# A change to a kernel

A Trainium2 kernel in Tile for eight cores. Each change is traced through the code before it is run; then its result is given, and at the end why.

## The inputs

From the reference program:

~~~python
D_MODEL = 1024
BATCH = 1
SEQ = 512
DEPTH = 2
CHUNK = 64
Q_BLOCK = 128
HEAD_DIM = 64
FOX_HEADS = 4
SB_HEADS = 4
SWA_HEADS = 8
SWA_KV_HEADS = 1
SWA_GROUP = SWA_HEADS // SWA_KV_HEADS
SWA_WINDOW = 128
WINDOW_CHUNKS = SWA_WINDOW // CHUNK
D_MIX = (FOX_HEADS + SB_HEADS + SWA_HEADS) * HEAD_DIM
FOX_W = FOX_HEADS * HEAD_DIM
SB_W = SB_HEADS * HEAD_DIM
SWA_W = SWA_HEADS * HEAD_DIM
SWA_KV_W = SWA_KV_HEADS * HEAD_DIM
IN_SPLITS = (FOX_W, FOX_W, FOX_W, FOX_HEADS, SB_W, SB_W, SB_W, SWA_W, SWA_KV_W, SWA_KV_W)
IN_COLS = sum(IN_SPLITS)
D_FF = 4 * D_MODEL
NUM_BUCKETS = 32
MAX_DISTANCE = 128
EPS = 1e-6
kernel_name = "hymba_style_fox_stickbreak_swa_sink_block"
_drawn_inputs = setup_float32
def setup_float32(seed: int = 0) -> dict:
    key = jax.random.key(0)
    ks = jax.random.split(key, 16)
    f32 = jnp.float32
    def gain(k, shape):
        return 1.0 + 0.02 * jax.random.normal(k, shape, f32)
    return {
        "x": jax.random.normal(ks[0], (BATCH, SEQ, D_MODEL), f32),
        "attn_norm_g": gain(ks[1], (DEPTH, D_MODEL)),
        "w_in": jax.random.normal(ks[2], (DEPTH, D_MODEL, IN_COLS), f32) * D_MODEL ** -0.5,
        "b_forget": jax.random.uniform(ks[3], (DEPTH, FOX_HEADS), f32, minval=1.0, maxval=4.0),
        "fox_q_norm_g": gain(ks[4], (DEPTH, HEAD_DIM)),
        "fox_k_norm_g": gain(ks[5], (DEPTH, HEAD_DIM)),
        "swa_q_norm_g": gain(ks[6], (DEPTH, HEAD_DIM)),
        "swa_k_norm_g": gain(ks[7], (DEPTH, HEAD_DIM)),
        "swa_sinks": 0.5 * jax.random.normal(ks[8], (DEPTH, SWA_HEADS), f32),
        "rel_bias": 0.5 * jax.random.normal(ks[9], (NUM_BUCKETS, SWA_HEADS), f32),
        "group_norm_g": gain(ks[10], (DEPTH, D_MIX)),
        "w_out": jax.random.normal(ks[11], (DEPTH, D_MIX, D_MODEL), f32) * D_MIX ** -0.5,
        "mlp_norm_g": gain(ks[12], (DEPTH, D_MODEL)),
        "w_up": jax.random.normal(ks[13], (DEPTH, D_MODEL, D_FF), f32) * D_MODEL ** -0.5,
        "w_down": jax.random.normal(ks[14], (DEPTH, D_FF, D_MODEL), f32) * D_FF ** -0.5,
    }
def setup_float32(seed=0):
    import zlib
    import numpy as np
    out = dict(_drawn_inputs(seed))
    spreads = {}
    factors = {'fox_q_norm_g': 8.0,
     'fox_k_norm_g': 7.959,
     'swa_q_norm_g': 5.359,
     'swa_k_norm_g': 5.168,
     'swa_sinks': 64.0,
     'group_norm_g': 3.053,
     'mlp_norm_g': 2.999}
    for name, (base, spread) in spreads.items():
        noise = np.random.default_rng([zlib.crc32(name.encode()), seed]).standard_normal(out[name].shape)
        drawn = base * np.exp(spread * noise) if base else spread * noise
        out[name] = jnp.asarray(drawn.astype(out[name].dtype))
    for name, factor in factors.items():
        out[name] = (out[name] * factor).astype(out[name].dtype)
    return out
def setup_inputs():
    return {k: jnp.asarray(v).astype(jnp.bfloat16) for k, v in setup_float32(0).items()}
~~~

## The kernel

This version passes the check below. Lines that stand in the diff are not repeated here, as marked.

~~~python
import math
import numpy as np
import ml_dtypes
import concourse.bass as bass
from concourse import mybir
AF = mybir.ActivationFunctionType
ALU = mybir.AluOpType
AX = mybir.AxisListType
BF = mybir.dt.bfloat16
HF = mybir.dt.float16
F32 = mybir.dt.float32
GROUPS = [list(range(8))]
NEG = -1e30
EPS = 1e-6
L = 2
def input_shard_spec():
    ax = ("core_a", "core_b", "hbm")
    return {"w_up": (None, None, ax), "w_down": (None, ax, None)}
def _bucket(rel):
    half, max_exact = 16, 8
    side = np.where(rel > 0, half, 0)
    n = np.abs(rel)
    n_large = np.maximum(n, max_exact).astype(np.float32)
    large = max_exact + (
        np.log(n_large / np.float32(max_exact)).astype(np.float32)
        / np.float32(math.log(128 / max_exact))
        * np.float32(half - max_exact)
    ).astype(np.int32)
    large = np.minimum(large, half - 1)
    return side + np.where(n < max_exact, n, large)
def _consts():
    p = np.arange(128)[:, None]
# ... lines 33 to 38 stand in the diff
    c["masks"] = np.where(p >= f, NEG, 0.0)
    c["ntri"] = np.where(p >= f, -1.0, 0.0)
    c["nones"] = -np.ones((128, 128))
    c["ones"] = np.ones((128, 128))
# ... lines 43 to 63 stand in the diff
    cf = np.zeros((2, 128, 5), np.float32)
    cf[:, :, 0] = EPS
    cf[1, :64, 0] = 1.0
    cf[:, :, 1] = 1.0
    cf[1, :64, 1] = 0.0
# ... lines 69 to 85 stand in the diff
    with (
        tc.sbuf_pool(name="sb", bufs=1) as sb,
        tc.sbuf_pool(name="wk", bufs=1) as wk,
        tc.sbuf_pool(name="bigp", bufs=4) as bigp,
        tc.psum_pool(name="ps", bufs=8) as pp,
    ):
        nc.scalar.preload_act_table_set("natural_log_exp_and_others")
        def ps(name, dt=F32):
            n = 512 if dt == F32 else 1024
            return pp.tile([128, n], dt, tag="b", name=name)
        def big8(name, shape):
            t = bigp.tile([128, 4096], HF, tag="big8", name=name)
            a = t[0:shape[0], :]
            if len(shape) == 3:
                return a.rearrange("p (a b) -> p a b", a=shape[1])
            return a.rearrange("p (a b c) -> p a b c", a=shape[1], b=shape[2])
        mm = nc.tensor.matmul
# ... lines 103 to 116 stand in the diff
        WU = [sb.tile([128, 8, 512], BF, name=f"w_u{l}") for l in range(L)]
# ... lines 118 to 195 stand in the diff
        nc.gpsimd.memset(VT[:], 1.0)
        nc.gpsimd.memset(VE[:], 1.0)
        nc.gpsimd.memset(ES[:], 0.0)
# ... lines 199 to 259 stand in the diff
            mm(zr[:, 128:512], anti, bc(BR[:, 1:2, :], [128, 3, 128]), start=False, stop=False, skip_group_check=True)
            for c in range(8):
                j, o = c // 2, c % 2
                ks = 64 * (c - 1)
                lo = 64 if c == 0 else 0
                mm(zr[64 * o:64 * o + 64, 128 * j + lo:128 * j + 128], QT[64:128, 64 * c:64 * c + 64],
                   KT[64:128, ks + lo:ks + 128], start=False, stop=True, skip_group_check=True)
            return zr
        def swa_max(l, zr):
            mx = wk.tile([128, 4], F32, name="mx")
            nc.vector.tensor_reduce(mx[:], zr[:].rearrange("p (j k) -> p j k", j=4), AX.X, ALU.max)
            nm = wk.tile([128, 4], BF, name="nm")
            nc.vector.tensor_scalar(nm[:], mx[:], skf[:, 0, l:l + 1], -1.0, ALU.max, ALU.mult)
            es = wk.tile([128, 4], F32, name="es")
            act(es[:], nm[:], AF.Exp, bias=skf[:, 0, l:l + 1])
            nc.vector.tensor_copy(ES[:, :, 0:64], bc(es[:].unsqueeze(2), [128, 4, 64]))
            return nm
        def swa_exp(l, QT, KT, nm):
            zt = ps("zt")
            mm(zt[:, 0:128], anti, BT[:, 0:2, :], start=True, stop=False, skip_group_check=True)
            mm(zt[:, 128:512], anti, bc(BT[:, 2:4, :].unsqueeze(1), [128, 3, 2, 64]), start=False, stop=False, skip_group_check=True)
            for j in range(4):
                mm(zt[:, 128 * j:128 * j + 128], bc(nm[:, j:j + 1], [128, 128]), ident, start=False, stop=False, skip_group_check=True)
            for c in range(8):
                q = QT[64:128, 64 * c:64 * c + 64]
                o = zt[:, 64 * c:64 * c + 64]
                if c % 2:
                    mm(o, KT[64:128, 64 * (c - 1):64 * (c + 1)], q, start=False, stop=True, skip_group_check=True)
                else:
                    mm(zt[0:64, 64 * c:64 * c + 64], KT[64:128, 64 * c:64 * c + 64], q, start=False, stop=True, skip_group_check=True)
                    if c:
                        mm(zt[64:128, 64 * c:64 * c + 64], KT[64:128, 64 * (c - 1):64 * c], q, start=False, stop=True, skip_group_check=True)
            pT = wk.tile([128, 512], HF, name="pTs")
            act(pT[:], zt[:], AF.Exp)
            return pT
        def swa_av(l, pT, msg):
            po = ps("pos")
            for j in range(4):
# ... lines 298 to 304 stand in the diff
            act(rc[64:128, :], rc[64:128, :], AF.Exp, scale=-1.0)
            tt(msg[64:128, :], po[64:128, :], rc[64:128, :], ALU.mult)
        def fox(l, QT, KT, ff, msg):
            f1 = wk.tile([128, 4], F32, name="f1")
            nc.vector.tensor_scalar(f1[:], ff[:], skf[:, 1, l:l + 1], -1.0, ALU.add, ALU.mult)
            f2 = wk.tile([128, 4], F32, name="f2")
            nc.vector.tensor_scalar(f2[:], f1[:], 30.0, None, ALU.min)
            act(f2[:], f2[:], AF.Exp)
            act(f2[:], f2[:], AF.Ln, bias=1.0)
            nlf = wk.tile([128, 4], F32, name="nlf")
            tt(nlf[:], f1[:], f2[:], ALU.max)
            nh = wk.tile([128, 2, 4], BF, name="nh")
            nc.vector.tensor_copy(nh[:, 0, :], nlf[:])
            tt(nh[:, 1, :], nlf[:], nh[:, 0, :], ALU.subtract)
            pc = ps("pc")
            mm(pc[:, 0:4], cpre[:, 0:128], nh[:, 0, :], start=True, stop=False, skip_group_check=True)
            mm(pc[:, 0:4], cpre[:, 0:128], nh[:, 1, :], start=False, stop=False, skip_group_check=True)
            for i in range(3):
                for h in range(2):
                    mm(pc[:, i + 1:4], ones, bc(nh[:, h, i:i + 1], [128, 3 - i]), start=False, stop=(i == 2 and h == 1), skip_group_check=True)
            ncum = wk.tile([128, 4], F32, name="ncum")
            nc.vector.tensor_copy(ncum[:], pc[:, 0:4])
            zr = swa_rows(l, QT, KT)
            nm_s = swa_max(l, zr)
            mp = wk.tile([128, 4], F32, name="mp")
            for j in range(4):
                n = 128 * (j + 1)
                z = ps("zrow")
                first = True
                for i in range(j + 1):
                    for h in range(2):
                        mm(z[:, 128 * i:n], bc(nh[:, h, i:i + 1], [128, 128]), cpre[:, 0:n - 128 * i], start=first, stop=False, skip_group_check=True)
                        first = False
                mm(z[:, 128 * j:n], ident, cst("masku"), start=False, stop=False, skip_group_check=True)
                mm(z[:, 0:n], QT[0:64, 128 * j:n], KT[0:64, 0:n], start=False, stop=True, skip_group_check=True)
                nc.vector.tensor_reduce(mp[:, j:j + 1], z[:, 0:n], AX.X, ALU.max)
            pTs = swa_exp(l, QT, KT, nm_s)
            nm = wk.tile([128, 4], BF, name="nmf")
            nc.vector.tensor_scalar(nm[:], mp[:], -1.0, None, ALU.mult)
            pTf = []
            for kb in range(4):
                n = 512 - 128 * kb
                z = ps("zT")
                mm(z[:, 0:128], ident, cst("maskt"), start=True, stop=False, skip_group_check=True)
                for j in range(kb, 4):
                    mm(z[:, 128 * (j - kb):128 * (j - kb) + 128], bc(nm[:, j:j + 1], [128, 128]), ident, start=False, stop=False, skip_group_check=True)
                mm(z[:, 0:n], KT[0:64, 128 * kb:128 * kb + 128], QT[0:64, 128 * kb:512], start=False, stop=True, skip_group_check=True)
                p = wk.tile([128, 512], HF, name=f"pT{kb}")
                act(p[:, 0:n], z[:, 0:n], AF.Exp, bias=ncum[:, kb:kb + 1])
                pTf.append(p)
# ... lines 355 to 361 stand in the diff
            tt(msg[0:64, :], po[0:64, :], rc[0:64, :], ALU.mult)
        def stick(l, QT, KT, ff, msg):
            zs, ls = [], []
            for kb in range(4):
                n = 512 - 128 * kb
                z = ps("zT")
                mm(z[:, 0:n], KT[0:64, 128 * kb:128 * kb + 128], QT[0:64, 128 * kb:512], start=True, stop=False, skip_group_check=True)
                mm(z[:, 0:128], ident, cst("masks"), start=False, stop=True, skip_group_check=True)
                a = wk.tile([128, 512], F32, name=f"az{kb}")
                nc.vector.tensor_scalar(a[:, 0:n], z[:, 0:n], 30.0, None, ALU.min)
                act(a[:, 0:n], a[:, 0:n], AF.Exp)
                act(a[:, 0:n], a[:, 0:n], AF.Ln, bias=1.0)
                lt = wk.tile([128, 512], HF, name=f"lt{kb}")
                stt(lt[:, 0:n], z[:, 0:n], 60000.0, a[:, 0:n], ALU.min, ALU.max)
                zs.append(z)
                ls.append(lt)
            zr = swa_rows(l, QT, KT)
            nm_s = swa_max(l, zr)
            pTs = swa_exp(l, QT, KT, nm_s)
            ats = [None] * 4
            for kb in (3, 2, 1, 0):
                n = 512 - 128 * kb
                z = zs[kb]
                for jb in range(kb, 4):
                    m = 512 - 128 * jb
                    mm(z[:, n - m:n], cst("ntri") if jb == kb else cst("nones"), ls[jb][:, 0:m], start=False, stop=(jb == 3), skip_group_check=True)
                p = wk.tile([128, 512], HF, name=f"pT{kb}")
                act(p[:, 0:n], z[:, 0:n], AF.Exp)
                ats[kb] = p
# ... lines 391 to 459 stand in the diff
            with cmp.Else():
                stick(l, QT, KT, ff, msg)
            oR = sb.tile([128, 8, 64], HF, name=f"oR{l}")
            with tc.collective(replica_groups=GROUPS, shared_outs=[oR[:]], sems=1) as cc:
                inc = cc.remote_dma_broadcast_einops(
                    oR[:], msg[:].rearrange("p (s f) -> p s f", s=8), remote_sem=cc.sems[0], rearrange="R p S f -> S p R f")
                cc.wait_inc(cc.sems[0], inc, acquire=[oR[:]])
            sq = wk.tile([128, 8, 64], BF, name="sqo")
            act(sq[:], oR[:], AF.Square)
            og = wk.tile([128, 8, 64], HF, name="og")
            tt(og[:], oR[:], bc(gcol[:, 32 + 8 * l:40 + 8 * l].unsqueeze(2), [128, 8, 64]), ALU.mult)
            pgn = ps("pgn")
            for i in range(4):
                mm(pgn[:, 0:128], cst("mfull"), sq[:, i::4, :], start=(i == 0), stop=False, skip_group_check=True)
            for i in range(4):
                mm(pgn[:, 0:64], cst("mswa"), sq[:, 4 + i, :], start=False, stop=False, skip_group_check=True)
                mm(pgn[:, 64:128], cst("mswa"), sq[:, i, :], start=False, stop=(i == 3), skip_group_check=True)
            Tg = wk.tile([128, 2, 64], F32, name="Tg")
            act(Tg[:].rearrange("p a f -> p (a f)"), pgn[:, 0:128], AF.Ln, bias=epsc)
            act(Tg[:], Tg[:], AF.Exp, scale=-0.5)
            mix = wk.tile([128, 2, 4, 64], HF, name="mix")
            tt(mix[:], og[:].rearrange("p (a r) f -> p a r f", a=2), bc(Tg[:].unsqueeze(2), [128, 2, 4, 64]), ALU.mult)
            mixf = mix[:].rearrange("p a r f -> p (a r) f")
            xm = sb.tile([128, 8, 64], F32, name=f"xm{l}")
            xg = sb.tile([128, 8, 64], HF, name=f"xg{l}")
            hM = big8(f"hM{l}", [128, 8, 8, 64])
            with tc.collective(replica_groups=GROUPS, shared_outs=[hM], sems=4) as cc:
                for p in range(4):
                    px = ps("px")
                    for c in (2 * p, 2 * p + 1):
                        for R in range(8):
                            mm(px[:, 64 * (c % 2):64 * (c % 2) + 64], WO[l][:, R, 128 * c:128 * c + 128], mixf[:, R, :],
# ... lines 492 to 502 stand in the diff
            stt(a2[:], al[:], 256.0, al[:], ALU.mult, ALU.mult)
# ... lines 504 to 511 stand in the diff
                    mm(pU[f][:], WU[l][:, k, 128 * f:128 * f + 128], hM[:, k], start=(k == 0), stop=(k == 7))
            U = []
            for f in range(4):
                u = wk.tile([128, 512], HF, name=f"u{f}")
                act(u[:], pU[f][:], AF.Relu, scale=1.0 / 16)
                tt(u[:], u[:], u[:], ALU.mult)
                U.append(u)
            D = big8(f"D{l}", [128, 8, 8, 64])
            DR = big8(f"DR{l}", [128, 8, 8, 64])
            xn = sb.tile([128, 8, 64], F32, name=f"xn{l}")
            last = l == L - 1
            if not last:
                hN = big8(f"hN{l}", [128, 8, 8, 64])
                sG = sb.tile([128, 8, 64], F32, name=f"sG{l}")
                xgn = sb.tile([128, 8, 64], HF, name=f"xgn{l}")
                shared = [DR, hN, sG[:]]
                nsem = 9
            else:
                yT = sb.tile([128, 8, 64], BF, name="yT")
                yrow = sb.tile([64, 4, 256], BF, name="yrow")
                yp = [bigp.tile([128, 4096], BF, tag="big8", name=f"yall{p}")[0:64, :].rearrange("p (a b c) -> p a b c", a=2, b=8) for p in range(2)]
# ... lines 533 to 542 stand in the diff
                        for f in range(4):
                            mm(pD[:], WD[l][:, f, 128 * c:128 * c + 128], U[f][:], start=(f == 0), stop=(f == 3))
                        dst = D[:, c].rearrange("p s f -> p (s f)")
                        if c % 2 == 0:
                            act(dst, pD[:], AF.Copy)
                        else:
# ... lines 549 to 555 stand in the diff
                        mm(pR[:, 0:128], ident, DR[:, s, R, :], start=(R == 0), stop=(R == 7))
                    t = wk.tile([128, 2, 64], F32, name="t")
# ... lines 558 to 570 stand in the diff
                        for c in range(2):
                            nc.tensor.transpose(py[0:64, 128 * c:128 * c + 128], yT[:, 2 * p + c, :], ident)
# ... lines 573 to 591 stand in the diff
                    nc.sync.dma_start(
                        out=out[0, :, 256 * p:256 * p + 256].rearrange("(r p) d -> p r d", p=64), in_=yall[p])
~~~

## The check

Each version is built for the chip and then run in the instruction-level simulator with its race detector on. The run must end, and the outputs must be finite and agree with the reference within bounds. A version can fail by a data race, a semaphore race, a deadlock, NaN or inf, wrong values, a read of memory that it has not written, or a refusal by the build. The simulator fills memory that was never written with NaN and refuses most reads of bytes that still belong to an earlier tile. Tile gives a tile its slot at its first write; tiles of one tag take their slots in the order in which the code first writes them, while other ready work may be reordered; a deadlock over slots is found when the kernel is built. The race detector takes semaphore waits and drains, with what follows from them, as order. Queue order serves between TensorE's matmuls and transposes, except in the row-tile case below; on another engine it does not order a compute instruction's write after an earlier compute instruction's read, whatever the distance. It also counts as data races, when nothing orders them, two engines on one PSUM bank and 32-partition quadrant, reads included; two matmuls from different row tiles of one tiling mode into one bank and quadrant; and two Pool instructions in which different Q7 cores both read or both write the same 16 partitions, the cores being counted from each operand's start partition. A wait on an engine's compute instruction covers its earlier compute instructions. Most reads of SBUF or PSUM bytes last written under another tensor's name are refused, padding included.

## Change 1, to the kernel above

~~~diff
--- before.py
+++ after.py
@@ -33,6 +33,7 @@
     f = np.arange(128)[None, :]
     c = {}
     c["ident"] = (p == f) * 1.0
+    c["mean"] = np.full((128, 128), 1 / 1024)
     c["anti"] = (p + f == 127) * 1.0
     c["masku"] = np.where(f > p, NEG, 0.0)
     c["maskt"] = np.where(p > f, NEG, 0.0)
@@ -43,21 +44,19 @@
     c["cpre"] = (np.arange(128)[:, None] <= np.arange(512)[None, :]) * 1.0
     c["mfull"] = np.where((p < 64) & (f < 64), 1 / 256, np.where((p >= 64) & (f >= 64), 1 / 512, 0.0))
     c["mswa"] = np.where((p >= 64) & (f >= 64), 1 / 512, 0.0)
-    c["mean"] = np.full((128, 128), 1 / 1024)
     rel = np.arange(192) - 127
     b = _bucket(rel)
     e = np.zeros((128, 384))
     for i in range(191):
         e[b[i], i] = 1.0
         e[b[190 - i], 192 + i] = 1.0
-    c["onehot"] = e
     offs, mats, o = {}, [], 0
     for k, v in c.items():
         offs[k] = (o, v.shape[1])
         o += v.shape[1]
         mats.append(v)
     big = np.concatenate(mats, axis=1).astype(ml_dtypes.bfloat16)
-    idh = ((p == f) * 1.0).astype(np.float16)
+    oneh = e[0:32].astype(ml_dtypes.bfloat16)
     blk = np.where((p < 64) & (f < 64), 1 / 64, 0.0) + np.where((p >= 64) & (f >= 64), 1 / 64, 0.0)
     low = np.where((p >= 64) & (f >= 64), 1 / 64, 0.0)
     mn = np.stack([blk, low]).astype(ml_dtypes.bfloat16)
@@ -69,17 +68,17 @@
     cf[:, :, 2] = 1.0 - cf[:, :, 1]
     cf[:, :, 3] = EPS
     cf[:, :, 4] = cf[:, :, 0] / 256.0
-    return big, offs, mn, cf, idh
+    return big, offs, mn, cf, oneh
 def kernel(tc, ins, outs):
     nc = tc.nc
     pid = nc.partition_id()
     is_sb = pid >= 4
     out = outs[0]
-    big, offs, mn_np, cf_np, idh_np = _consts()
+    big, offs, mn_np, cf_np, oneh_np = _consts()
     cbig_d = nc.inline_tensor(big, name="cbig")
     cmn_d = nc.inline_tensor(mn_np, name="cmn")
     cf_d = nc.inline_tensor(cf_np, name="cf")
-    idh_d = nc.inline_tensor(idh_np, name="idh")
+    oneh_d = nc.inline_tensor(oneh_np, name="oneh")
     tab_d = nc.dram_tensor("tab", [8, 2, 192], BF, kind="Internal")
     def bc(ap, shape):
         return ap.to_broadcast(shape)
@@ -103,14 +102,14 @@
         act = nc.scalar.activation
         tt = nc.vector.tensor_tensor
         stt = nc.vector.scalar_tensor_tensor
-        xt = [sb.tile([128, 1024], BF, name=f"xt{j}") for j in range(4)]
         cb = sb.tile([128, big.shape[1]], BF, name="cb")
         cfm = sb.tile([128, 5], F32, name="cfm")
-        idh = sb.tile([128, 128], HF, name="idh_s")
+        oneh = sb.tile([32, 384], BF, name="oneh_s")
         cmn = sb.tile([128, 128], BF, name="cmn_s")
         xo = sb.tile([64, 1024], BF, name="xo")
         rel = sb.tile([32, 8], BF, name="rel")
-        G = sb.tile([52, 128], BF, name="grow")
+        G = sb.tile([48, 128], BF, name="grow")
+        G2 = sb.tile([4, 128], BF, name="grow2")
         sk = sb.tile([128, 2, 2], BF, name="sk")
         W = [sb.tile([128, 8, 385], BF, name=f"w_in{l}") for l in range(L)]
         WO = [sb.tile([128, 8, 1024], BF, name=f"w_o{l}") for l in range(L)]
@@ -118,78 +117,116 @@
         WD = [sb.tile([128, 4, 1024], BF, name=f"w_d{l}") for l in range(L)]
         base = pid * 64 + is_sb * 516
         hd4 = pid % 4
-        def load_w_in(l, eng):
+        def load_w_in(l):
             src = ins["w_in"][l]
+            r = []
             for dst, off, n in (
                 (0, base, 64), (64, pid * 64 + 1540, 64), (128, base + 256, 64),
-                (192, 2052, 64), (256, base + 512, 64), (320, 2116, 64), (384, hd4 + 768, 1),
+                (192, 2052, 128), (320, base + 512, 64), (384, hd4 + 768, 1),
             ):
                 sl = src[:, bass.ds(off, n)] if not isinstance(off, int) else src[:, off:off + n]
-                eng.dma_start(out=W[l][:, :, dst:dst + n], in_=sl.rearrange("(k p) c -> p k c", p=128))
-        nc.sync.dma_start(out=xt[0][:], in_=ins["x"][0, 0:128, :])
-        nc.sync.dma_start(out=cb[:], in_=cbig_d[:, :])
-        nc.sync.dma_start(out=idh[:], in_=idh_d[:, :])
-        nc.sync.dma_start(out=xt[1][:], in_=ins["x"][0, 128:256, :])
-        nc.sync.dma_start(out=rel[:], in_=ins["rel_bias"][:, :])
-        a_n = ins["attn_norm_g"]
-        nc.sync.dma_start(out=G[0:16, :], in_=a_n.rearrange("l (c p) -> (l c) p", p=128))
-        nc.sync.dma_start(out=G[16:32, :], in_=ins["mlp_norm_g"].rearrange("l (c p) -> (l c) p", p=128))
-        for l in range(L):
-            nc.sync.dma_start(
-                out=G[32 + 8 * l:40 + 8 * l, :].rearrange("r (t p) -> r t p", t=2),
-                in_=ins["group_norm_g"][l].rearrange("(t r p) -> r t p", t=2, p=64))
+                r.append(nc.sync.dma_start(out=W[l][:, :, dst:dst + n], in_=sl.rearrange("(k p) c -> p k c", p=128)))
+            return r
+        nc.sync.dma_start(out=xo[:], in_=ins["x"][0, bass.ds(pid * 64, 64), :])
+        nc.scalar.dma_start(out=G[0:16, :], in_=ins["attn_norm_g"].rearrange("l (c p) -> (l c) p", p=128))
+        nc.sync.dma_start(out=cb[:, 0:256], in_=cbig_d[:, 0:256])
+        nc.scalar.dma_start(out=rel[:], in_=ins["rel_bias"][:, :])
+        nc.scalar.dma_start(out=oneh[:], in_=oneh_d[:, :])
+        load_w_in(0)
+        nc.sync.dma_start(out=cmn[:], in_=cmn_d[bass.ds(is_sb, 1)].rearrange("a p c -> (a p) c"))
+        nc.sync.dma_start(out=cfm[:], in_=cf_d[bass.ds(is_sb, 1)].rearrange("a p c -> (a p) c"))
         for i, nm in enumerate(("fox_q_norm_g", "fox_k_norm_g")):
-            nc.sync.dma_start(out=G[48 + 2 * i:50 + 2 * i, 0:64], in_=ins[nm][:, :])
+            nc.sync.dma_start(out=G2[2 * i:2 + 2 * i, 0:64], in_=ins[nm][:, :])
         for i, nm in enumerate(("swa_q_norm_g", "swa_k_norm_g")):
-            nc.sync.dma_start(out=G[48 + 2 * i:50 + 2 * i, 64:128], in_=ins[nm][:, :])
-        load_w_in(0, nc.sync)
-        nc.sync.dma_start(out=xt[2][:], in_=ins["x"][0, 256:384, :])
-        nc.sync.dma_start(out=xt[3][:], in_=ins["x"][0, 384:512, :])
-        nc.sync.dma_start(out=cfm[:], in_=cf_d[bass.ds(is_sb, 1)].rearrange("a p c -> (a p) c"))
-        nc.sync.dma_start(out=cmn[:], in_=cmn_d[bass.ds(is_sb, 1)].rearrange("a p c -> (a p) c"))
+            nc.sync.dma_start(out=G2[2 * i:2 + 2 * i, 64:128], in_=ins[nm][:, :])
+        nc.sync.dma_start(out=cb[:, 256:], in_=cbig_d[:, 256:])
         for l in range(L):
             nc.sync.dma_start(out=sk[:, 0, l:l + 1], in_=ins["swa_sinks"][l, bass.ds(pid, 1)].partition_broadcast(128))
             nc.sync.dma_start(out=sk[:, 1, l:l + 1], in_=ins["b_forget"][l, bass.ds(hd4, 1)].partition_broadcast(128))
-        nc.sync.dma_start(out=xo[:], in_=ins["x"][0, bass.ds(pid * 64, 64), :])
-        def load_rest(l):
-            for h in range(2):
-                nc.sync.dma_start(
-                    out=WO[l][64 * h:64 * h + 64, :, :],
-                    in_=ins["w_out"][l, 512 * h:512 * h + 512, :].rearrange("(r p) c -> p r c", p=64))
-            nc.sync.dma_start(out=WU[l][:], in_=ins["w_up"][l].rearrange("(k p) f -> p k f", p=128))
-            nc.sync.dma_start(out=WD[l][:], in_=ins["w_down"][l].rearrange("(k p) f -> p k f", p=128))
-        load_rest(0)
-        load_w_in(1, nc.sync)
-        load_rest(1)
+        nc.scalar.dma_start(out=G[16:32, :], in_=ins["mlp_norm_g"].rearrange("l (c p) -> (l c) p", p=128))
+        for l in range(L):
+            nc.scalar.dma_start(
+                out=G[32 + 8 * l:40 + 8 * l, :].rearrange("r (t p) -> r t p", t=2),
+                in_=ins["group_norm_g"][l].rearrange("(t r p) -> r t p", t=2, p=64))
+        def after(dmas, ins_):
+            for d in dmas:
+                tc.add_manual_dep(d.ins, ins_.ins.name, mybir.DependencyInfo(
+                    mybir.DependencyClass.Sync, mybir.DependencyReason.DATA), reason="load order")
+        def load_wo(l):
+            return [nc.sync.dma_start(
+                out=WO[l][64 * h:64 * h + 64, 4 * q:4 * q + 4, :],
+                in_=ins["w_out"][l, 512 * h + 256 * q:512 * h + 256 * q + 256, :].rearrange("(r p) c -> p r c", p=64))
+                for q in range(2) for h in range(2)]
+        def load_mlp(l):
+            r = []
+            for q in range(2):
+                r.append(nc.sync.dma_start(out=WU[l][:, 4 * q:4 * q + 4, :], in_=ins["w_up"][l, 512 * q:512 * q + 512, :].rearrange("(k p) f -> p k f", p=128)))
+            for q in range(2):
+                r.append(nc.sync.dma_start(out=WD[l][:, 2 * q:2 * q + 2, :], in_=ins["w_down"][l, 256 * q:256 * q + 256, :].rearrange("(k p) f -> p k f", p=128)))
+            return r
         def cst(k):
             o, n = offs[k]
             return cb[:, o:o + n]
         ident, anti, ones, cpre = cst("ident"), cst("anti"), cst("ones"), cst("cpre")
-        hT0 = big8("hT0", [128, 8, 512])
-        ssq = sb.tile([128, 4], F32, name="ssq")
-        r0 = sb.tile([128, 4], F32, name="r0")
-        for j in range(4):
-            junk = wk.tile([128, 1024], BF, name="junk")
-            if j % 2 == 0:
-                act(junk[:], xt[j][:], AF.Square, accum_out=ssq[:, j:j + 1])
-            else:
-                stt(junk[:], xt[j][:], 1.0, xt[j][:], ALU.mult, ALU.mult, accum_out=ssq[:, j:j + 1])
-        gcol = sb.tile([128, 52], F32, name="gcol")
+        eps_t = sb.tile([128, 1], F32, name="eps_t")
+        nc.vector.memset(eps_t[:], EPS)
+        epsc = eps_t[:, 0:1]
+        onef = sb.tile([1, 1], F32, name="onef")
+        nc.vector.memset(onef[:], 1.0)
+        def mean_sq(x, name):
+            xsq = wk.tile([128, 8, 64], BF, name="xsq")
+            act(xsq[:], x[:], AF.Square)
+            pS = ps("pS")
+            for c in range(8):
+                mm(pS[:, 0:64], cst("mean"), xsq[:, c, :], start=(c == 0), stop=(c == 7))
+            return pS
+        def row_scale(pS, name):
+            ln = sb.tile([128, 64], F32, name="ln" + name)
+            act(ln[:], pS[:, 0:64], AF.Ln, bias=epsc)
+            al = sb.tile([128, 64], F32, name="al" + name)
+            act(al[:], ln[:], AF.Exp, scale=-0.5)
+            nc.vector.tensor_scalar(al[:], al[:], 1.0, None, ALU.min)
+            return ln, al
+        def scaled_ms(pS, al, name):
+            so = sb.tile([128, 64], F32, name="so" + name)
+            stt(so[:], pS[:, 0:64], EPS, al[:], ALU.add, ALU.mult)
+            tt(so[:], so[:], al[:], ALU.mult)
+            return so
+        def send_rows(dst, x, c0, c1, gidx, al):
+            for c in range(c0, c1):
+                stt(dst[:, c, :], x[:, c, :], gcol[:, gidx + c:gidx + c + 1], al[:], ALU.mult, ALU.mult)
+        xres = sb.tile([128, 8, 64], F32, name="xres")
+        gcol = sb.tile([128, 48], F32, name="gcol")
+        pt = ps("pxo", BF)
+        for c in range(8):
+            nc.tensor.transpose(pt[:, 64 * c:64 * c + 64], xo[:, 128 * c:128 * c + 128], ident[0:64, 0:64])
+        nc.vector.tensor_copy(xres[:].rearrange("p c f -> p (c f)"), pt[:, 0:512])
         pg = ps("pg", BF)
-        nc.tensor.transpose(pg[:, 0:52], G[:, :], ident[0:52, 0:52])
-        nc.vector.tensor_copy(gcol[:], pg[:, 0:52])
+        nc.tensor.transpose(pg[:, 0:16], G[0:16, :], ident[0:16, 0:16])
+        nc.vector.tensor_copy(gcol[:, 0:16], pg[:, 0:16])
+        pS0 = mean_sq(xres, "x")
+        ln0, al = row_scale(pS0, "x")
+        hX = big8("hX", [128, 8, 8, 64])
+        sX = sb.tile([128, 8, 64], F32, name="sX")
+        xgX = sb.tile([128, 8, 64], HF, name="xgX")
+        with tc.collective(replica_groups=GROUPS, shared_outs=[hX, sX[:]], sems=5) as cc:
+            for p in range(4):
+                s = slice(2 * p, 2 * p + 2)
+                send_rows(xgX, xres, 2 * p, 2 * p + 2, 0, al)
+                inc = cc.remote_dma_broadcast_einops(hX[:, s], xgX[:, s, :], remote_sem=cc.sems[p], repeat="R p c f -> S p c R f")
+                cc.wait_inc(cc.sems[p], inc, acquire=[hX[:, s]])
+            so = scaled_ms(pS0, al, "x")
+            inc = cc.remote_dma_broadcast_einops(sX[:], so[:], remote_sem=cc.sems[4], repeat="R p f -> S p R f")
+            cc.wait_inc(cc.sems[4], inc, acquire=[sX[:]])
+        pg = ps("pg2", BF)
+        nc.tensor.transpose(pg[:, 0:4], G2[:, :], ident[0:4, 0:4])
         gA = sb.tile([128, 2], F32, name="gA")
         gB = sb.tile([128, 2], F32, name="gB")
-        nc.vector.tensor_scalar(gA[:], gcol[:, 48:50], cfm[:, 1:2], cfm[:, 2:3], ALU.mult, ALU.add)
+        nc.vector.tensor_scalar(gA[:], pg[:, 0:2], cfm[:, 1:2], cfm[:, 2:3], ALU.mult, ALU.add)
         nc.vector.tensor_scalar(gA[:], gA[:], 0.125, None, ALU.mult)
-        nc.vector.tensor_scalar(gB[:], gcol[:, 50:52], cfm[:, 1:2], cfm[:, 2:3], ALU.mult, ALU.add)
+        nc.vector.tensor_scalar(gB[:], pg[:, 2:4], cfm[:, 1:2], cfm[:, 2:3], ALU.mult, ALU.add)
         skf = sb.tile([128, 2, 2], F32, name="skf")
         nc.vector.tensor_copy(skf[:], sk[:])
-        epsc = cfm[:, 3:4]
-        W0 = big8("W0", [128, 8, 512])[:, :, 0:385]
-        for k in range(8):
-            nc.vector.tensor_scalar(W0[:, k, :], W[0][:, k, :], gcol[:, k:k + 1], None, ALU.mult)
-        WI = [W0, W[1]]
         VT = sb.tile([128, 4, 4, 64], HF, name="VT")
         VE = sb.tile([128, 4, 128], HF, name="VE")
         ES = sb.tile([128, 4, 128], BF, name="ES")
@@ -199,61 +236,27 @@
         BR = sb.tile([128, 2, 128], BF, name="BR")
         BT = sb.tile([128, 4, 64], BF, name="BT")
         pt = ps("ptab")
-        mm(pt[0:8, 0:384], rel[:, :], cst("onehot")[0:32, :], start=True, stop=True)
+        mm(pt[0:8, 0:384], rel[:, :], oneh[:, :], start=True, stop=True)
         tab_s = sb.tile([8, 384], BF, name="tab_s")
         nc.vector.tensor_copy(tab_s[:], pt[0:8, 0:384])
-        nc.gpsimd.dma_start(out=tab_d[:, :, :].rearrange("h a c -> h (a c)"), in_=tab_s[:])
+        nc.sync.dma_start(out=tab_d[:, :, :].rearrange("h a c -> h (a c)"), in_=tab_s[:])
         def toep_ap(which, start, np_, nf):
             a = tab_d[bass.ds(pid, 1), which, start:start + nf]
             return bass.AP(a.tensor, a.offset, [[1, np_], [1, nf]])
         for h in range(2):
-            nc.gpsimd.dma_start(out=BR[64 * h:64 * h + 64, 1, :], in_=toep_ap(0, 0, 64, 128))
-        nc.gpsimd.dma_start(out=BT[:, 1, :], in_=toep_ap(1, 0, 128, 64))
-        nc.gpsimd.dma_start(out=BT[0:64, 2, :], in_=toep_ap(1, 64, 64, 64))
-        nc.gpsimd.dma_start(out=BT[64:128, 2, :], in_=toep_ap(1, 0, 64, 64))
-        nc.gpsimd.tensor_copy(BR[:, 0, :], BR[:, 1, :])
-        nc.gpsimd.memset(BR[64:128, 0, 0:64], NEG)
-        nc.gpsimd.tensor_copy(BT[:, 0, :], BT[:, 2, :])
-        nc.gpsimd.memset(BT[0:64, 0, :], NEG)
-        nc.gpsimd.tensor_copy(BT[:, 3, :], BT[:, 1, :])
-        for j in range(4):
-            act(r0[:, j:j + 1], ssq[:, j:j + 1], AF.Ln, scale=1.0 / 1024, bias=epsc)
-            act(r0[:, j:j + 1], r0[:, j:j + 1], AF.Exp, scale=-0.5)
-            hrow = wk.tile([128, 1024], HF, name="hrow")
-            nc.vector.tensor_scalar(hrow[:], xt[j][:], r0[:, j:j + 1], None, ALU.mult)
-            pt = ps("ptr", HF)
-            for c in range(8):
-                nc.tensor.transpose(pt[:, 128 * c:128 * c + 128], hrow[:, 128 * c:128 * c + 128], idh[:])
-            for hh in range(2):
-                dst = hT0[:, 4 * hh:4 * hh + 4, 128 * j:128 * j + 128]
-                src = pt[:, 512 * hh:512 * hh + 512].rearrange("p (c r) -> p c r", c=4)
-                if hh == 0:
-                    act(dst, src, AF.Copy)
-                else:
-                    nc.vector.tensor_copy(dst, src)
-        xres = sb.tile([128, 8, 64], F32, name="xres")
-        pt = ps("pxo", BF)
-        for c in range(8):
-            nc.tensor.transpose(pt[:, 64 * c:64 * c + 64], xo[:, 128 * c:128 * c + 128], ident[0:64, 0:64])
-        nc.vector.tensor_copy(xres[:].rearrange("p c f -> p (c f)"), pt[:, 0:512])
-        def mean_sq(x, name):
-            xsq = wk.tile([128, 8, 64], BF, name="xsq")
-            act(xsq[:], x[:], AF.Square)
-            pS = ps("pS")
-            for c in range(8):
-                mm(pS[:, 0:64], cst("mean"), xsq[:, c, :], start=(c == 0), stop=(c == 7))
-            return pS
-        def send_gain(lns, gidx, name):
-            al = sb.tile([128, 64], F32, name="al" + name)
-            act(al[:], lns[:], AF.Exp, scale=-0.5)
-            nc.vector.tensor_scalar(al[:], al[:], 1.0, None, ALU.min)
-            ga = sb.tile([128, 8, 64], F32, name="ga" + name)
-            nc.gpsimd.tensor_tensor(ga[:], bc(al[:].unsqueeze(1), [128, 8, 64]),
-                                    bc(gcol[:, gidx:gidx + 8].unsqueeze(2), [128, 8, 64]), ALU.mult)
-            return al, ga
-        lns = sb.tile([128, 64], F32, name="lns0")
-        act(lns[:], mean_sq(xres, "x")[:, 0:64], AF.Ln, bias=epsc)
-        al, ga = send_gain(lns, 16, "o0")
+            nc.sync.dma_start(out=BR[64 * h:64 * h + 64, 1, :], in_=toep_ap(0, 0, 64, 128))
+        nc.sync.dma_start(out=BT[:, 1, :], in_=toep_ap(1, 0, 128, 64))
+        nc.sync.dma_start(out=BT[0:64, 2, :], in_=toep_ap(1, 64, 64, 64))
+        nc.sync.dma_start(out=BT[64:128, 2, :], in_=toep_ap(1, 0, 64, 64))
+        nc.vector.tensor_copy(BR[:, 0, :], BR[:, 1, :])
+        nc.vector.memset(BR[64:128, 0, 0:64], NEG)
+        nc.vector.tensor_copy(BT[:, 0, :], BT[:, 2, :])
+        nc.vector.memset(BT[0:64, 0, :], NEG)
+        nc.vector.tensor_copy(BT[:, 3, :], BT[:, 1, :])
+        late = load_wo(0) + load_mlp(0)
+        pg = ps("pg3", BF)
+        nc.tensor.transpose(pg[:, 0:32], G[16:48, :], ident[16:48, 16:48])
+        nc.vector.tensor_copy(gcol[:, 16:48], pg[:, 0:32])
         def swa_rows(l, QT, KT):
             zr = ps("zr")
             mm(zr[:, 0:128], anti, BR[:, 0, :], start=True, stop=False, skip_group_check=True)
@@ -298,7 +301,7 @@
                 mm(po[:, 128 * j:128 * j + 128], ES[:, j, :], ident, start=(j == 0), stop=False, skip_group_check=True)
             for c in range(8):
                 j = c // 2
-                lhs = VT[:, j, 2:4, :] if c % 2 else VE[:, j, :]
+                lhs = VT[:, j, 0:2, :] if c % 2 else VE[:, j, :]
                 mm(po[:, 64 * c:64 * c + 64], lhs, pT[:, 64 * c:64 * c + 64], start=False, stop=True, skip_group_check=True)
             rc = wk.tile([128, 512], F32, name="rcs")
             act(rc[64:128, :], po[0:64, :], AF.Ln)
@@ -355,7 +358,7 @@
             swa_av(l, pTs, msg)
             po = ps("po")
             for kb in range(4):
-                mm(po[:, 128 * kb:512], VT[:, kb, 0:2, :], pTf[kb][:, 0:512 - 128 * kb], start=(kb == 0), stop=(kb == 3), skip_group_check=True)
+                mm(po[:, 128 * kb:512], VT[:, kb, 2:4, :], pTf[kb][:, 0:512 - 128 * kb], start=(kb == 0), stop=(kb == 3), skip_group_check=True)
             rc = wk.tile([128, 512], F32, name="rcf")
             act(rc[0:64, :], po[64:128, :], AF.Ln)
             act(rc[0:64, :], rc[0:64, :], AF.Exp, scale=-1.0)
@@ -391,69 +394,54 @@
             swa_av(l, pTs, msg)
             po = ps("po")
             for kb in range(4):
-                mm(po[0:64, 128 * kb:512], VT[:, kb, 0, :], ats[kb][:, 0:512 - 128 * kb], start=(kb == 0), stop=(kb == 3), skip_group_check=True)
+                mm(po[0:64, 128 * kb:512], VT[:, kb, 2, :], ats[kb][:, 0:512 - 128 * kb], start=(kb == 0), stop=(kb == 3), skip_group_check=True)
             nc.vector.tensor_copy(msg[0:64, :], po[0:64, :])
-        hT = hT0
+        hT = hX.rearrange("p c r f -> p c (r f)")
         xcur = xres
-        sgat = None
+        sgat = sX
         for l in range(L):
             pA, pB = ps("pA"), ps("pB")
             pV = [ps(f"pV{j}") for j in range(4)]
-            if l == 0:
+            for k in range(8):
+                mm(pA[:], W[l][:, k, 0:128], hT[:, k, :], start=(k == 0), stop=(k == 7))
+                mm(pB[:], W[l][:, k, 128:256], hT[:, k, :], start=(k == 0), stop=(k == 7))
                 for j in range(4):
-                    r = slice(128 * j, 128 * j + 128)
-                    for k in range(8):
-                        mm(pA[:, r], WI[l][:, k, 0:128], hT[:, k, r], start=(k == 0), stop=(k == 7), skip_group_check=True)
-                    for k in range(8):
-                        mm(pB[:, r], WI[l][:, k, 128:256], hT[:, k, r], start=(k == 0), stop=(k == 7), skip_group_check=True)
-                    for k in range(8):
-                        mm(pV[j][:, 0:129], hT[:, k, r], WI[l][:, k, 256:385], start=(k == 0), stop=(k == 7), skip_group_check=True)
-            else:
-                for k in range(8):
-                    mm(pA[:], WI[l][:, k, 0:128], hT[:, k, :], start=(k == 0), stop=(k == 7))
-                    mm(pB[:], WI[l][:, k, 128:256], hT[:, k, :], start=(k == 0), stop=(k == 7))
-                    for j in range(4):
-                        mm(pV[j][:, 0:129], hT[:, k, 128 * j:128 * j + 128], WI[l][:, k, 256:385], start=(k == 0), stop=(k == 7))
-            rcol = None
-            if sgat is not None:
-                sx = sb.tile([128, 512], HF, name="sx")
-                nc.vector.tensor_scalar(sx[:], sgat[:].rearrange("p r f -> p (r f)"), cfm[:, 4:5], None, ALU.mult)
-                onef = sb.tile([1, 1], F32, name="onef")
-                nc.vector.memset(onef[:], 1.0)
-                pr = ps("prc")
-                sflat = sgat[:].rearrange("p r f -> p (r f)")
-                for j in range(4):
-                    mm(pr[:, j:j + 1], sflat[0:1, 128 * j:128 * j + 128], onef[:], start=True, stop=True)
-                rcol = sb.tile([128, 4], F32, name="rcol")
-                act(rcol[:], pr[:, 0:4], AF.Ln)
-                act(rcol[:], rcol[:], AF.Exp, scale=-0.5)
+                    mm(pV[j][:, 0:129], hT[:, k, 128 * j:128 * j + 128], W[l][:, k, 256:385], start=(k == 0), stop=(k == 7))
+            sflat = sgat[:].rearrange("p r f -> p (r f)")
+            sx = sb.tile([128, 512], HF, name="sx")
+            nc.vector.tensor_scalar(sx[:], sflat, cfm[:, 4:5], None, ALU.mult)
+            pr = ps("prc")
+            for j in range(4):
+                mm(pr[:, j:j + 1], sflat[0:1, 128 * j:128 * j + 128], onef[:], start=True, stop=True)
+            rcol = sb.tile([128, 4], F32, name="rcol")
+            act(rcol[:], pr[:, 0:4], AF.Ln)
+            act(rcol[:], rcol[:], AF.Exp, scale=-0.5)
             QT = sb.tile([128, 512], HF, name=f"QT{l}")
             KT = sb.tile([128, 512], HF, name=f"KT{l}")
             for pX, dst, g in ((pB, KT, gB), (pA, QT, gA)):
                 sq = wk.tile([128, 512], HF, name="sq")
                 act(sq[:], pX[:], AF.Square, scale=1.0 / 16)
                 pn = ps("pn")
-                mm(pn[:], cmn[:], sq[:], start=True, stop=(sgat is None))
+                mm(pn[:], cmn[:], sq[:], start=True, stop=False)
                 T = wk.tile([128, 512], F32, name="T")
-                if sgat is None:
-                    act(T[:], pn[:], AF.Ln, bias=cfm[:, 0:1], scale=256.0)
-                else:
-                    mm(pn[:], ident, sx[:], start=False, stop=True)
-                    act(T[:], pn[:], AF.Ln, scale=256.0)
+                mm(pn[:], ident, sx[:], start=False, stop=True)
+                act(T[:], pn[:], AF.Ln, scale=256.0)
                 act(T[:], T[:], AF.Exp, scale=-0.5)
                 stt(dst[:], pX[:], g[:, l:l + 1], T[:], ALU.mult, ALU.mult)
             ff = sb.tile([128, 4], F32, name=f"ff{l}")
             for j in range(4):
-                o = VT[:, j, 0::3, :]
+                o = VT[:, j, 1:3, :]
                 i = pV[j][:, 0:128].rearrange("p (a d) -> p a d", a=2)
-                if rcol is None:
-                    nc.vector.tensor_copy(o, i)
-                    nc.vector.tensor_copy(ff[:, j:j + 1], pV[j][:, 128:129])
-                else:
-                    nc.vector.tensor_scalar(o, i, rcol[:, j:j + 1], None, ALU.mult)
-                    nc.vector.tensor_scalar(ff[:, j:j + 1], pV[j][:, 128:129], rcol[:, j:j + 1], None, ALU.mult)
-            nc.gpsimd.tensor_copy(VE[0:64, :, 64:128], VT[0:64, :, 3, :])
-            nc.gpsimd.tensor_copy(VE[64:128, 1:4, 64:128], VT[64:128, 0:3, 3, :])
+                last_v = nc.vector.tensor_scalar(o, i, rcol[:, j:j + 1], None, ALU.mult)
+                nc.vector.tensor_scalar(ff[:, j:j + 1], pV[j][:, 128:129], rcol[:, j:j + 1], None, ALU.mult)
+            if l == 0:
+                late += load_w_in(1)
+            else:
+                late = load_wo(1) + load_mlp(1)
+            if l:
+                after(late, last_v)
+            nc.gpsimd.tensor_copy(VE[0:64, :, 64:128], VT[0:64, :, 1, :])
+            nc.gpsimd.tensor_copy(VE[64:128, 1:4, 64:128], VT[64:128, 0:3, 1, :])
             msg = sb.tile([128, 512], HF, name=f"msg{l}")
             with tc.If(pid < 4) as cmp:
                 fox(l, QT, KT, ff, msg)
@@ -492,11 +480,11 @@
                                start=(R == 0), stop=(R == 7), skip_group_check=True)
                     s = slice(2 * p, 2 * p + 2)
                     tt(xm[:, s, :], px[:, 0:128].rearrange("p (c f) -> p c f", c=2), xcur[:, s, :], ALU.add)
-                    tt(xg[:, s, :], xm[:, s, :], ga[:, s, :], ALU.mult)
+                    send_rows(xg, xm, 2 * p, 2 * p + 2, 16 + 8 * l, al)
                     inc = cc.remote_dma_broadcast_einops(hM[:, s], xg[:, s, :], remote_sem=cc.sems[p], repeat="R p c f -> S p c R f")
                     cc.wait_inc(cc.sems[p], inc, acquire=[hM[:, s]])
-            lnm = sb.tile([128, 64], F32, name=f"lnm{l}")
-            act(lnm[:], mean_sq(xm, f"m{l}")[:, 0:64], AF.Ln, bias=epsc)
+            pSm = mean_sq(xm, f"m{l}")
+            lnm, aln = row_scale(pSm, f"m{l}")
             r2 = sb.tile([128, 64], F32, name=f"r2{l}")
             act(r2[:], lnm[:], AF.Exp, scale=-1.0)
             a2 = sb.tile([128, 64], F32, name=f"a2{l}")
@@ -504,8 +492,7 @@
             ia = sb.tile([128, 64], F32, name=f"ia{l}")
             nc.vector.reciprocal(ia[:], a2[:])
             stt(r2[:], ia[:], 65536.0, r2[:], ALU.mult, ALU.mult)
-            if l + 1 < L:
-                al, ga = send_gain(lnm, 8, f"i{l}")
+            al = aln
             pU = [ps(f"pU{f}") for f in range(4)]
             for k in range(8):
                 for f in range(4):
@@ -533,10 +520,9 @@
                 yall = [yp[p // 2][:, p % 2] for p in range(4)]
                 shared = [DR] + yp
                 nsem = 8
-            if not last:
-                pS2 = ps("pS2")
+            xs = wk.tile([128, 8, 64], BF, name="xs")
             with tc.collective(replica_groups=GROUPS, shared_outs=shared, sems=nsem) as cc:
-                for p in range(4):
+                def down(p):
                     s = slice(2 * p, 2 * p + 2)
                     for c in (2 * p, 2 * p + 1):
                         pD = ps("pD")
@@ -549,7 +535,7 @@
                             nc.vector.tensor_copy(dst, pD[:])
                     inc = cc.remote_dma_broadcast_einops(DR[:, s], D[:, s], remote_sem=cc.sems[p], rearrange="R p c S f -> S p c R f")
                     cc.wait_inc(cc.sems[p], inc, acquire=[DR[:, s]])
-                for p in range(4):
+                def total(p):
                     s = slice(2 * p, 2 * p + 2)
                     pR = ps("pR")
                     for R in range(8):
@@ -558,13 +544,10 @@
                     tt(t[:], pR[:, 0:128].rearrange("p (c f) -> p c f", c=2), bc(r2[:].unsqueeze(1), [128, 2, 64]), ALU.mult)
                     if not last:
                         tt(xn[:, s, :], t[:], xm[:, s, :], ALU.add)
-                        tt(xgn[:, s, :], xn[:, s, :], ga[:, s, :], ALU.mult)
+                        send_rows(xgn, xn, 2 * p, 2 * p + 2, 8, al)
                         inc = cc.remote_dma_broadcast_einops(hN[:, s], xgn[:, s, :], remote_sem=cc.sems[4 + p], repeat="R p c f -> S p c R f")
                         cc.wait_inc(cc.sems[4 + p], inc, acquire=[hN[:, s]])
-                        xs = wk.tile([128, 2, 64], BF, name="xs")
-                        act(xs[:], xn[:, s, :], AF.Square)
-                        for c in range(2):
-                            mm(pS2[:, 0:64], cst("mean"), xs[:, c, :], start=(p == 0 and c == 0), stop=(p == 3 and c == 1))
+                        act(xs[:, s, :], xn[:, s, :], AF.Square)
                     else:
                         tt(yT[:, s, :], t[:], xm[:, s, :], ALU.add)
                         py = ps("py", BF)
@@ -573,19 +556,25 @@
                         nc.vector.tensor_copy(yrow[:, p, :], py[0:64, 0:256])
                         inc = cc.remote_dma_broadcast_einops(yall[p], yrow[:, p, :], remote_sem=cc.sems[4 + p], repeat="R p f -> S p R f")
                         cc.wait_inc(cc.sems[4 + p], inc, acquire=[yall[p]])
+                down(0)
+                down(1)
+                down(2)
+                total(0)
+                down(3)
+                total(1)
+                total(2)
+                total(3)
                 if not last:
-                    so = sb.tile([128, 64], F32, name="so")
-                    a2 = sb.tile([128, 64], F32, name="a2n")
-                    tt(a2[:], al[:], al[:], ALU.mult)
-                    stt(so[:], pS2[:, 0:64], EPS, a2[:], ALU.add, ALU.mult)
+                    pS2 = ps("pS2")
+                    for c in range(8):
+                        mm(pS2[:, 0:64], cst("mean"), xs[:, c, :], start=(c == 0), stop=(c == 7))
+                    so = scaled_ms(pS2, al, "n")
                     inc = cc.remote_dma_broadcast_einops(sG[:], so[:], remote_sem=cc.sems[8], repeat="R p f -> S p R f")
                     cc.wait_inc(cc.sems[8], inc, acquire=[sG[:]])
             if not last:
                 hT = hN.rearrange("p c r f -> p c (r f)")
                 xcur = xn
-                lns = sb.tile([128, 64], F32, name="lns1")
-                act(lns[:], pS2[:, 0:64], AF.Ln, bias=epsc)
-                al, ga = send_gain(lns, 24, "o1")
+                _, al = row_scale(pS2, "n")
                 sgat = sG
             else:
                 for p in range(4):
~~~

### Trace

1. Hunks in order.
- `_consts`: "mean" moves next to "ident"; "onehot" leaves `cb` and becomes `oneh` [32, 384]; the fp16 identity goes.
- Tiles: `xt` and `idh` go, `oneh` comes, `G` shrinks to 48 rows, and `G2` [4, 128] is new.
- Loads: `W` columns 192 to 319 come in one DMA, DMAs are spread over sync and scalar, and `cb` is loaded in two parts.
- Prologue: `xres`, `gcol` [128, 48], `mean_sq`, and a new collective filling `hX` and `sX` with 5 semaphores. `pg`, `pg2` and `pg3` replace one transpose.
- Table: its DMAs move to sync and its copies to VectorE.
- `VT` slots: V of swa is now in 1, the other V in 2.
- Layer loop: both layers use `sgat`, and `after` adds manual edges at l = 1.
- MLP: `send_rows` replaces `ga`; `down` and `total` interleave; `pS2` moves behind them.

2. Constants. `ident` is key one, columns 0 to 127. "mean" is key two, columns 128 to 255. `cb[:, 0:256]` covers exactly both, and `cb[:, 256:]` the rest. `oneh = e[0:32]` has 32 rows and 384 columns, so `mm(pt[0:8, 0:384], rel[:, :], oneh[:, :]` contracts 32 rows against `rel` [32, 8]. Buckets run 0 to 31, so no row is lost.

3. Is every byte of `G2` written before it is transposed? i = 0 writes rows 0:2 and i = 1 rows 2:4, once in columns 0:64 and once in 64:128. All four rows of 128 columns are filled. `nc.tensor.transpose(pg[:, 0:4], G2[:, :], ident[0:4, 0:4])` starts at partition 0 on both operands. `gA` reads PSUM columns 0:2 and `gB` 2:4, each with one PSUM tensor and two fp32 pointer scalars from `cfm`, which is legal.

4. `G`: rows 0:16 hold attn, 16:32 mlp, 32:48 group norm. The first transpose takes `G[0:16, :]` with `ident[0:16, 0:16]`, start partition 0, into `gcol[:, 0:16]`.
The last one is `nc.tensor.transpose(pg[:, 0:32], G[16:48, :], ident[16:48, 16:48])`. Shapes agree: 32 rows in, 32 columns out, and the identity block is a true identity, since both slices begin at 16. The values would be right.
Is start partition 16 legal for TensorE? The contraction rows are partitions 16 to 47. The Trainium skill's page on TensorE says that the row tile position follows where lhsT and rhs start in SBUF and must be one of 0, 32, 64 or 96. Sixteen is none of these, and rows 16 to 47 straddle two 32-row groups. The row mask has one bit per 32 rows, so no mask names that span.

5. Does the old code bear on this? It transposed `G[:, :]` from partition 0 with `ident[0:52, 0:52]`. Printed matmuls elsewhere start at 0 or 64, as in `QT[64:128, ...]` and `KT[64:128, ...]`. Start 16 is new here. The DMAs into `G[16:32, :]` and `G[32 + 8 * l:...]` are not TensorE operands and are not bound by it. Nothing splits the transpose or moves the rows to an aligned start, so the operand reaches the builder as written.

6. Remaining places: first collective. p = 0 sends chunks 0:2 on `cc.sems[0]`, p = 3 chunks 6:8 on `sems[3]`, and `so` goes on `sems[4]`: five semaphores, each with one increment set and one wait. `send_rows(xgX, xres, ..., 0, al)` needs `gcol[:, 0:8]`, written by the first transpose copy. `sX` and `hX` are acquired before layer 0 reads them.

7. Scale algebra. `hX` carries x·g·al, and `so` is (ms + EPS)·al·al. `rcol` = so^-0.5, so V becomes x·g / sqrt(ms + EPS). For q and k, `sx` adds cfm column 4, which is EPS/256 of `so` on normed halves and 1/256 on the others; with the scale of 256 that gives the same normalisation. For the MLP, `stt(r2[:], ia[:], 65536.0, ...)` uses the `al` that `send_rows` sent with, and `al = aln` comes after it. Consistent.

8. `VT`. Columns 256:320 of `W` are swa V (2052 + 64 = 2116), and 320:384 the pid V. `o = VT[:, j, 1:3, :]` puts them in slots 1 and 2, leaving ones in 0 and 3. swa uses 0:2 (ones, V) and reads its sum from `po[0:64]`; fox uses 2:4 (V, ones) and its sum from `po[64:128]`; stick uses slot 2. `VE` copies slot 1. All agree.

9. PSUM slots: layer start holds pA, pB, four pV, prc and one pn, eight in all; the second pn waits for the first, whose readers need no further bank. In the MLP, pD and pR alternate and release, and `pS2` is written only after `total(3)`. No cycle appears. `big8` takes hX, hM, DR, hN, then D in hX's slot, whose last reader is layer 0's projection.

10. `after(late, last_v)` adds edges between layer 1's loads and a VectorE instruction already traced. Which end waits is decided by the builder's convention. The guarding name "load order" and the call site fit a DMA waiting for `last_v`, and `last_v` does not read those weights, so no cycle is seen.

11. Weighing. Data flow, semaphores and slots hold in the printed lines. One operand is outside a stated hardware rule on every schedule: `G[16:48, :]` with `ident[16:48, 16:48]` at partition 16. That would be met when the instruction is built, ahead of any simulation. The forecast is a refusal by the build; the remaining doubt is whether the builder enforces the start partition for a transpose.

Verdict before the run: the build refuses it (chance of passing: 10 in 100).

### Result

The version was refused by the build.

~~~text
AssertionError: Matmult input 0 (cb_114) accesses 32 partitions starting at partition 16; an SBUF/PSUM operand of a non-DMA instruction must start at partition 0 (up to 128 partitions), 64 (up to 64) or 32 or 96 (up to 32)
~~~

## Trying a fix

Step 4 found it: `cb_114` is the tile of `ident[16:48, 16:48]`, 32 partitions from 16, and `G[16:48, :]` starts there too. A repair must start both operands at an allowed partition; transposing all 48 rows from 0 leaves every load and gain index alone.

~~~diff
--- before.py
+++ after.py
@@ -256,6 +256,6 @@
         late = load_wo(0) + load_mlp(0)
         pg = ps("pg3", BF)
-        nc.tensor.transpose(pg[:, 0:32], G[16:48, :], ident[16:48, 16:48])
-        nc.vector.tensor_copy(gcol[:, 16:48], pg[:, 0:32])
+        nc.tensor.transpose(pg[:, 0:48], G[:, :], ident[0:48, 0:48])
+        nc.vector.tensor_copy(gcol[:, 16:48], pg[:, 16:48])
         def swa_rows(l, QT, KT):
             zr = ps("zr")
~~~

Both operands now start at partition 0 with 48 rows, and `G` has all 48 loaded. Columns 16 to 47 of `pg3` hold the same gains as before, while `gcol[:, 0:16]` is left alone. The bank count is unchanged. The risk lies in what the refusal hid: the direction of the edges in `after`, and the new collective with its `big8` slots. The traced order supports both, so a pass is likely. Chance of passing: 82 in 100.

The patched version passed the check.

The run confirms that the refusal is gone and that nothing it hid fails the check; it was not a run on a chip. The patch cures the fault for the check and adds no DMA. It gives up only the late transpose's size: rows 0 to 15 of `G` go through TensorE again. Another place to mend is the tile: the 32 late rows could have one of their own, starting at partition 0, and be transposed with `ident[0:32, 0:32]`.

## Why change 1 failed

The start rule for non-DMA operands decides the case. The message states it, and the Trainium skill's TensorE page gives the same starts for the row tile position. Before the change one transpose read `G[:, :]` with `ident[0:52, 0:52]`, both from partition 0, so no row inside `G` had to be a legal start.

On a chip. The build refuses this version, so no program exists and nothing reaches a chip.

On a chip. The build refuses this version, so no program exists and nothing reaches a chip.

The trace in hindsight. The forecast was right. Steps 4 and 5 decided it and hold. Two wordings elsewhere are wrong: step 11 says "One operand" but names two, and step 9 says that pD and pR alternate, while the code writes six pD, in `down(0)` to `down(2)`, before the first pR.

Two closings rested on guesses. Step 9's "the second pn waits for the first" assumes a slot choice; `prc` also frees a bank, once `rcol` is read from it. Step 10 left the direction of `after` to "the builder's convention".

The result settles the doubt in step 11: the builder does enforce the start partition for a transpose. The patched version keeps the lines of steps 6 to 10 and passes, so none of them fails the check there.

To carry over. When a change splits a whole-tile transpose into row slices, check the start partition and the row count of both the data and the identity slice: 0 with up to 128, 64 with up to 64, 32 or 96 with up to 32. By the message, this rule binds every SBUF or PSUM operand of a non-DMA instruction, not only a transpose. A DMA that fills the same rows at partition 16 is not evidence that a TensorE read may start there.
